# A change to a kernel

A Trainium2 kernel in raw Bass. Each change is traced through the code before it is run; then its result is given, and at the end why.

## The inputs

From the reference program:

~~~python
D_MODEL = 1024
BATCH = 1
SEQ = 128
DEPTH = 2
DEC_BATCH = 1
DEC_SEQ = 256
PAST_LEN = 128
GRID_W = 64
N_EVEN = (DEPTH + 1) // 2
N_ODD = DEPTH // 2
H_RET = 4
RET_DK = 128
RET_DV = 128
RET_W = H_RET * RET_DV
RET_CHUNK = 128
H_DIFF = 4
DIFF_QK = 64
DIFF_V = 128
DIFF_W = H_DIFF * DIFF_V
Q_BLOCK = 128
ROPE_BASE = 10000.0
HY_BANDS = 16
HY_EMB = 1 + 2 * HY_BANDS
HY_FH = 64
HY_DECAY_TARGET = 1e-2
HY_FAST = 0.3
HY_SLOW = 1.5
HY_SHIFT = 0.05
N_EXPERTS = 16
N_GROUPS = 4
TOP_K = 2
D_FF_EXPERT = 512
ALPHA = (2 * DEPTH) ** 0.25
BETA = (8 * DEPTH) ** -0.25
LN_EPS = 1e-5
kernel_name = 'hybrid_retention_diffattn_hyena_moe_diffusion_step'
~~~

The reference program's inputs, by name, type and shape:

~~~text
x_prompt: float32 [1, 128, 1024]
x_sample: float32 [1, 256, 1024]
cache_diff_k: float32 [1, 1, 128, 4, 128]
cache_diff_v: float32 [1, 1, 128, 4, 128]
state_ret_fwd: float32 [1, 1, 4, 128, 128]
state_ret_bwd: float32 [1, 1, 4, 128, 128]
c: float32 [1, 1024]
c_ctx: float32 [1024]
ada_w: float32 [2, 1024, 6144]
ada_b: float32 [2, 6144]
ln_w: float32 [2, 2, 1024]
ln_b: float32 [2, 2, 1024]
ev_w_in: float32 [1, 1024, 3584]
ev_w_out: float32 [1, 1024, 1024]
ret_decay_fwd: float32 [1, 4]
ret_decay_bwd: float32 [1, 4]
ret_gn_w: float32 [1, 512]
diff_lambda: float32 [1, 4, 64]
diff_subln_w: float32 [1, 128]
hy_w_in: float32 [1, 1024, 3072]
hy_conv_w: float32 [1, 3, 3072]
hy_conv_b: float32 [1, 3072]
hy_ffn_w1: float32 [1, 33, 64]
hy_ffn_b1: float32 [1, 64]
hy_ffn_w2: float32 [1, 64, 64]
hy_ffn_b2: float32 [1, 64]
hy_ffn_w3: float32 [1, 64, 2048]
hy_freq: float32 [1, 64]
hy_filter_bias: float32 [1, 1024]
hy_w_out: float32 [1, 1024, 1024]
router_w: float32 [1024, 16]
router_bias: float32 [16]
moe_w_gate: float32 [2, 16, 1024, 512]
moe_w_up: float32 [2, 16, 1024, 512]
moe_w_down: float32 [2, 16, 512, 1024]
~~~

## The kernel

This version passes the check below. Parts that the changes do not touch are left out, as marked.

~~~python
import math
from contextlib import ExitStack
import concourse.bass as bass
from concourse import mybir
import numpy as np
F32 = mybir.dt.float32
I32 = mybir.dt.int32
ACT = mybir.ActivationFunctionType
ALU = mybir.AluOpType
AX = mybir.AxisListType.X
P = 128
D = 1024
KT = D // P
NT = 3
T = NT * P
CTX = P
H = 4
EV_CHUNKS = 7
NE = 16
NG = 4
FT = 4
BLK = 32
HALF = 256
MAX_BLOCKS = NE + 2 * T // BLK
HY_T = 24
FH = 64
EMB = 33
ALPHA = 4 ** 0.25
EPS = 1e-5
LAM_INIT = 0.8 - 0.6 * math.exp(0.0)
QK_SCALE = 64 ** -0.5
BIG = 1e30
ROUND = 1.5 * 2.0 ** 23
TWO_PI_HI = 6.28125
TWO_PI_LO = 2 * math.pi - 6.28125
RING = 6
MOE_RING = 9
CHUNK = 4096
STAGING = RING - 1
ADA_ORDER = [(0, 0), (0, 1), (0, 3), (0, 2), (0, 4), (0, 5), (1, 0), (1, 1), (1, 2), (1, 3), (1, 4), (1, 5)]
COLUMN_PAIRS = [p for p in ADA_ORDER if p[1] not in (2, 5)]
GATE_PAIRS = [p for p in ADA_ORDER if p[1] in (2, 5)]
def pair_chunks(layer, q):
    return [("ada", layer, 2 * q), ("ada", layer, 2 * q + 1)]
def matrix_chunks(name, first, last):
    return [(name, 0, c) for c in range(first, last)]
BEFORE = (pair_chunks(0, 0) + pair_chunks(0, 1) + matrix_chunks("ev_in", 0, 3) + pair_chunks(0, 3) + matrix_chunks("ev_in", 3, 7)
          + pair_chunks(0, 2) + pair_chunks(0, 4) + pair_chunks(0, 5) + matrix_chunks("ev_out", 0, 2))
BETWEEN = (pair_chunks(1, 0) + pair_chunks(1, 1) + pair_chunks(1, 2) + pair_chunks(1, 3) + matrix_chunks("hy_in", 0, 6)
# ... lines 50 to 53 left out
CHUNKS = MOE1 + 3 * NE
def ring_slots():
    slots = [(i + 4) % STAGING for i in range(len(BEFORE))] + [i % MOE_RING for i in range(3 * NE)]
    slots += [(i + 3) % STAGING for i in range(len(BETWEEN) - 5)] + [0, 1, 2, 3, 4] + [i % MOE_RING for i in range(3 * NE)]
    seen = [0] * MOE_RING
    held, full, before = [None] * MOE_RING, [], []
    for n, slot in enumerate(slots):
        seen[slot] += 1
        full.append(16 * seen[slot])
        before.append(held[slot])
        held[slot] = n
    return slots, full, before
SLOT, FULL, PREVIOUS = ring_slots()
K_ID, K_TRI, K_ONE, K_KEYG, K_KEYE, K_WF, K_LEFT, K_J, K_SIDE = 0, 128, 256, 384, 388, 404, 407, 408, 409
K_N = 473
M_RELF, M_RELB, M_MF, M_MB, M_XI, M_XB, M_RC, M_RS, M_DC, M_DS = (
    0, 128, 256, 384, 512, 640, 768, 1024, 1280, 1408)
M_N = 1536
DFT_N = 1280
def constants():
    i = np.arange(P)
    keep = np.zeros((P, K_N))
    keep[:, K_ID:K_ID + P] = np.eye(P)
    keep[:, K_TRI:K_TRI + P] = i[:, None] < i[None, :]
    keep[:, K_ONE:K_ONE + P] = 1
    keep[:, K_KEYG:K_KEYG + NG] = NG - np.arange(NG)
    keep[:, K_KEYE:K_KEYE + NE] = NE - np.arange(NE)
    n_ctx, n_smp = 2 * CTX - 1, 2 * (T - CTX) - 1
    keep[:, K_WF] = np.where(i == 0, 1, 2) / n_ctx
    keep[:, K_WF + 1] = np.where(i == 0, 1, 2) / n_smp
    keep[:, K_WF + 2] = 2 / n_smp
    keep[:, K_LEFT] = P - 1 - i
    keep[:, K_J] = i
    for side in range(2):
        for s in range(BLK):
            keep[[2 * side * BLK + s, (2 * side + 1) * BLK + s], K_SIDE + side * BLK + s] = 1
    mix = np.zeros((P, M_N))
    rel = i[None, :] - i[:, None]
    scale = P ** -0.5
    mix[:, M_RELF:M_RELF + P] = np.maximum(rel, 0)
    mix[:, M_RELB:M_RELB + P] = np.maximum(-rel, 0)
    mix[:, M_MF:M_MF + P] = (rel >= 0) * scale
    mix[:, M_MB:M_MB + P] = (rel <= 0) * scale
    mix[:, M_XI:M_XI + P] = i[None, :] + 1
    mix[:, M_XB:M_XB + P] = P - i[None, :]
    for tile in range(2):
        t = np.arange(tile * P, tile * P + P)
        for width, c0, s0 in ((128, M_RC, M_RS), (64, M_DC, M_DS)):
            quarter = width // 4
            inv = (10000.0 ** (-np.arange(quarter, dtype=np.float32) / quarter)).astype(np.float32)
            for a, pos in enumerate((t // 64, t % 64)):
                ang = (pos[:, None].astype(np.float32) * inv[None, :]).astype(np.float64)
                for two in range(2):
                    at = tile * width + (2 * a + two) * quarter
                    mix[:, c0 + at:c0 + at + quarter] = np.cos(ang)
                    mix[:, s0 + at:s0 + at + quarter] = np.sin(ang) * (1 if two else -1)
    dft = np.zeros((P, DFT_N))
    for n, base, tiles in ((n_ctx, 0, 1), (n_smp, 256, 2)):
# ... lines 112 to 129 left out
def trunk_program(nc, a, out):
    ctx = ExitStack()
    with ctx:
        def sb(name, shape, dt=F32):
            return ctx.enter_context(nc.sbuf_tensor(name, shape, dt))
        def sem(name):
            return ctx.enter_context(nc.semaphore(name))
        ring = sb("ring", [P, RING, CHUNK])
# ... lines 138 to 140 left out
        keep = sb("keep", [P, K_N])
# ... lines 142 to 145 left out
        bank = [ctx.enter_context(nc.psum_tensor(f"bank{i}", [P, 512], F32))[:, :] for i in range(8)]
        slots = nc.dram_tensor("slot_rows", [(MAX_BLOCKS + 2) * BLK, D], F32).ap()
        gates = nc.dram_tensor("gate_rows", [2, 2, 2, D], F32).ap()
        def at(off, *dims, rows=P, src=arena):
            n = math.prod(dims)
            v = src[0:rows, off:off + n]
            if len(dims) == 2:
                return v.rearrange("p (a b) -> p a b", b=dims[1])
            if len(dims) == 3:
                return v.rearrange("p (a b c) -> p a b c", b=dims[1], c=dims[2])
            return v
        top = [0]
        def tiny(*dims, rows=P):
            off = top[0]
            top[0] += math.prod(dims)
            return at(off, *dims, rows=rows, src=small)
        ident = keep[:, K_ID:K_ID + P]
        tri = keep[:, K_TRI:K_TRI + P]
        ones = keep[:, K_ONE:K_ONE + P]
        sides = keep[:, K_SIDE:K_SIDE + 2 * BLK]
        xf = x[:, :, :].rearrange("p t d -> p (t d)")
        hf = hT[:, :, :].rearrange("p k t -> p (k t)")
        router_w = tiny(KT, NE)
        router_b = tiny(NE)
        condT = tiny(KT * 2 + 32)
        modT = tiny(48, 2)
        gn_w = tiny(512)
        lam_in = tiny(4, 64)
        subln = tiny(P)
# ... lines 175 to 191 left out
        QR, KR, VR, GR, QD, KD, VD = range(EV_CHUNKS)
# ... lines 193 to 202 left out
        s_out = at(18432, 2, H, P)
        zeros = at(18432, D, rows=BLK)
        decay_bwd = s1[:, 0]
        qrT = at(0, H, T, src=hf)
        krT = at(1536, H, T, src=hf)
        rope_tmp = at(0, 512, src=xf)
        qxi = at(0, 4, H, P, src=xf)
        kz23 = at(2048, 2, 512, src=xf)
        ck_raw = at(2560, 512, src=xf)
        probs = at(0, 2, 2, 384, src=xf)
        adiff = at(1536, 2, 384, src=xf)
        adT = at(2304, 2, 384, src=xf)
        h_tok = at(0, NT, D)
        slot_in = at(3072, HALF)
        slot_inT = at(3328, 2, 4, BLK)
        gu_rows = at(3584, 512)
        silu_g = at(4096, FT, BLK)
        act_T = at(4224, FT, BLK)
        slot_out = at(4352, HALF)
        SPARE = 7168
        picked = at(8192, NT, 2, D)
        x0T = at(0, KT, T)
        ufT = at(3072, KT, T)
        u_tok = at(6144, NT, 512)
        win = [at(7680, NT, 512), at(0, NT, 512, src=hf)]
        hsd = at(9216, 2, NT, 512)
        spec = at(12288, 2, NT, 512)
        prod = at(15360, 4, 512)
        w3 = [at(12288, 2, 512, rows=FH), at(1536, 2, 512, rows=FH, src=hf)]
        vT = at(15360, 2, T)
        dft = at(17408, DFT_N)
        feat = at(18688, T, rows=EMB)
        arg = at(16384, T, rows=FH)
        turns = at(16768, T, rows=FH)
        sinT = at(19072, T, rows=FH)
        w1 = at(9216, FH, rows=EMB)
        w2 = at(9344, FH, rows=FH)
        xf_rows = hf.rearrange("p (t d) -> p t d", t=NT)
        LN_AT = [(0, at(4096, NT, D)), (14336, None), (3072, xf_rows), (14336, None)]
        R0 = 4608
        def rt(k, *dims):
            return at(R0 + 48 * k, *dims)
# ... lines 245 to 281 left out
        cT_mm, cT_act, cT_dve = sem("cT_mm"), sem("cT_act"), sem("cT_dve")
        mix_mm = [sem("mix_mm0"), sem("mix_mm1")]
        ln_in, ln_var, ln_sd, ln_rstd, ln_nrm, ln_w, x_rdy = [sem(n) for n in (
            "ln_in", "ln_var", "ln_sd", "ln_rstd", "ln_nrm", "ln_w", "x_ready")]
        x_again = sem("x_again")
        rlog_mm, rscore, htok_mm, htok_act = [sem(n) for n in ("rlog_mm", "rscore", "htok_mm", "htok_act")]
        mask_rdy, pos_mm, table_rdy, idx_rdy, zero_rdy, zeroed, scattered, ln_first = [sem(n) for n in (
            "mask_ready", "pos_mm", "table_ready", "idx_ready", "zero_ready", "zeroed", "scattered", "rows_scaled")]
        MS = [{n: sem(f"{n}_{layer}") for n in (
            "row_in", "rowT_mm", "rowT", "gu_mm", "gu_out", "guT_mm", "silu", "act", "down_mm", "slot_evac",
            "slot_stored")} for layer in range(2)]
        fmm, farg, fsin = sem("filter_mm"), sem("filter_arg"), sem("filter_sin")
        hyc_mm, hyc = sem("hycols_mm"), sem("hycols")
        hy_mm, hy_act, hy_dve = sem("hy_mm"), sem("hy_act"), sem("hy_dve")
        taps_in = [sem("taps_in0"), sem("taps_in1")]
        dft_in = sem("dft_in")
        tap_mm, tap_dve, sp_mm, sp_act, ut_mm, ut_act, us_mm, us_dve, inv_mm, inv_dve = [sem(n) for n in (
            "tap_mm", "tap_dve", "spec_mm", "spec_act", "ut_mm", "ut_act", "us_mm", "us_dve", "inv_mm", "inv_dve")]
        lnrow_in = sem("lnrow_in")
# ... lines 301 to 306 left out
        OUT_DMAS = 4
        def cols(w, c):
            return w[:, c * 512:(c + 1) * 512].rearrange("(k p) n -> p k n", p=P)
        def chunk_of(n):
            return BEFORE[n] if n < MOE0 else BETWEEN[n - HYBRID1]
        def chunk_at(*what):
            return BEFORE.index(what) if what in BEFORE else HYBRID1 + BETWEEN.index(what)
        def chunk_src(n):
            name, layer, c = chunk_of(n)
            return cols(a[{"ada": "ada_w", "ev_in": "ev_w_in", "ev_out": "ev_w_out", "hy_in": "hy_w_in", "hy_out": "hy_w_out"}[name]][layer], c)
        def used(n):
            name, layer, c = chunk_of(n)
            if name == "ada":
                return ada_mm, ADA_ORDER.index((layer, c // 2)) + 1
            if name == "ev_in":
                return proj_mm, NT * (c + 1)
            if name == "hy_in":
                return hy_mm, 4 * (c + 1)
            return mix_mm[0 if name == "ev_out" else 1], NT * (c + 1)
        def full(n):
            return ring_full[SLOT[n]], FULL[n]
        def slot_of(n):
            s = SLOT[n]
            return ring[:, s, :] if s < RING else at(SPARE + (s - RING) * CHUNK, CHUNK)
        def slot8(n):
            return slot_of(n).rearrange("p (k n) -> p k n", k=KT)
        def slot4(n):
            return slot_of(n).rearrange("p (k n) -> p k n", k=FT)
        def expert_matrix(sp, layer, e, s, j):
            src = a[("moe_w_gate", "moe_w_up", "moe_w_down")[j]][layer].rearrange("e d f -> (e d) f")
            rows = D if j < 2 else 512
            src = src[bass.ds(e * rows, rows), :].rearrange("(p k) n -> p k n" if j < 2 else "(k p) n -> p k n", p=P)
            dst = slot8(s + j) if j < 2 else slot4(s + j)
            sp.dma_start(dst, src).then_inc(ring_full[SLOT[s + j]], 16)
        block = ctx.enter_context(nc.Block())
        def counter(eng, name, value):
            reg = eng.alloc_register(name)
            eng.reg_mov(reg, value)
            return reg
        def wait_counted(eng, semaphore, reg, step):
            eng.wait_ge(semaphore, reg)
            eng.reg_add(reg, reg, step)
        def ln_rows(pool, n):
            off = LN_AT[n][0]
            l, s = n // 2, n % 2
            g = at(off, 2, D)
            pool.wait_ge(gate_out[n], 64)
            for group in range(2):
                pool.dma_start(g[:, group, :], gates[l, s, group:group + 1, :].to_broadcast([P, D])).then_inc(lnrow_in, 16)
            pool.dma_start(at(off + 2 * D, D), a["ln_w"][l, s:s + 1, :].to_broadcast([P, D])).then_inc(lnrow_in, 16)
            pool.dma_start(at(off + 3 * D, D), a["ln_b"][l, s:s + 1, :].to_broadcast([P, D])).then_inc(lnrow_in, 16)
        def ln_sum(n, t):
            r = LN_AT[n][1]
            return picked[:, t, 0, :] if r is None else r[:, t, :]
        def pool_ln(pool, n):
            b = at(LN_AT[n][0] + 3 * D, D)
            pool.wait_ge(ln_w, n + 1)
            pool.tensor_tensor(x[:, 0, :], ln_sum(n, 0), b, ALU.add).then_inc(x_rdy, 1)
        def pool_gates(pool, n):
            l, q = GATE_PAIRS[n]
            pool.wait_ge(mod_row, ADA_ORDER.index((l, q)) + 1)
            for j in range(4):
                pool.dma_start(gates[l, n % 2, :, j * HALF:j * HALF + HALF],
                               mod_rows[q][j * 32:j * 32 + 2, :]).then_inc(gate_out[n], 16)
        def pool_moe(pool, l):
            S = MS[l]
# ... lines 373 to 383 left out
            def row_quarters(block):
                pool.dma_start(slot_in, slots[bass.ds(block * BLK, BLK), :].rearrange("s (q c) -> (s q) c", q=4)).then_inc(S["row_in"], 16)
            row_quarters(0)
            with pool.Fori(1, blocks + 1) as b:
                pool.wait_ge(S["rowT_mm"], b)
                row_quarters(b)
            before_last = pool.value_load(table[0:1, NE - 1:NE], min_val=NE - 1, max_val=MAX_BLOCKS)
            pool.wait_ge(S["down_mm"], before_last)
            pool.tensor_tensor(idle, wsel[:, 0, 0:1], wsel[:, 0, 0:1], ALU.add).then_inc(idle_set, 1)
            pool.wait_ge(idle_set, 2 * l + 1)
            ln_rows(pool, 2 * l + 1)
            pool.wait_ge(S["row_in"], blocks * 16 + 16)
            pool.wait_ge(S["slot_stored"], blocks * 64 + 64)
            pool.wait_ge(S["rowT"], blocks + 1)
            pool.tensor_tensor(idle, wsel[:, 0, 0:1], wsel[:, 0, 0:1], ALU.add).then_inc(idle_set, 1)
            pool.wait_ge(idle_set, 2 * l + 2)
            for t in range(NT):
                for r in range(2):
                    pool.indirect_dma_start(picked[:, t, r, :], None, slots[:, :],
                                            bass.IndirectOffsetOnAxis(ap=idx[:, r * NT + t:r * NT + t + 1], axis=0)).then_inc(gathered[t], 16)
        def hy_half_loads(pool, half):
            for k in range(2):
                pool.dma_start(w3[half][:, k, :], a["hy_ffn_w3"][0][:, k * D + half * 512:k * D + half * 512 + 512]).then_inc(taps_in[half], 16)
            pool.dma_start(win[half], a["c_win"][:, half * 512:half * 512 + 512].rearrange("(t p) n -> p t n", p=P)).then_inc(taps_in[half], 16)
        ROPED = (QR, KR, QD, KD)
        def act_proj_count(c):
            return sum(1 if k in ROPED else NT for k in range(c + 1))
        def dve_proj_count(c):
            return sum(2 if k in ROPED else 0 for k in range(c + 1))
        def act_ada(act, l, q, b):
            act.wait_ge(ada_mm, ADA_ORDER.index((l, q)) + 1)
            act.activation(mod_rows[q], b[:, 0:HALF], ACT.Copy).then_inc(mod_row, 1)
        def pe_condition(pe):
            pe.wait_ge(cond_act, 1)
            pe.transpose(bank[7][:, 0:16], cond_rows, ident[0:16, 0:16]).then_inc(condT_mm, 1)
            pe.wait_ge(condT_rdy, 1)
# ... lines 420 to 432 left out
        def pe_ada_columns(pe, l, q, b):
            pe.wait_ge(mod_row, ADA_ORDER.index((l, q)) + 1)
            for j in range(2):
                last = pe.transpose(b[:, j * P:(j + 1) * P], mod_rows[q][:, j * P:(j + 1) * P], ident)
            last.then_inc(modT_mm, 1)
        def dve_ada_columns(dve, l, q, b):
            dve.wait_ge(modT_mm, COLUMN_PAIRS.index((l, q)) + 1)
            src = b[:, 0:2 * P].rearrange("p (j o s) -> p o j s", j=2, o=4)[:, :, :, 0:2]
            dst = modT[:, 8 * q:8 * q + 8, :].rearrange("p (o j) g -> p o j g", o=4)
            if q in (0, 3):
                dve.tensor_copy(dst, src).then_inc(modT_rdy, 1)
            else:
                dve.tensor_scalar(dst, src, 1.0, None, ALU.add).then_inc(modT_rdy, 1)
        def pe_modulate(pe, m):
            for k in range(KT):
                if k >= 4:
                    pe.wait_ge(hT_dve if k % 2 else hT_act, 4 * m + (k - 4) // 2 + 1)
                for t in range(NT):
                    if k == 0 and m > 0:
                        pe.wait_ge(x_rdy, NT * (m - 1) + t + 1)
                    last = pe.transpose(bank[3 + k % 4][:, t * P:(t + 1) * P], x[:, t, k * P:(k + 1) * P], ident)
                last.then_inc(xT_mm, 1)
# ... lines 455 to 472 left out
        QKT = [(QR, qrT), (KR, krT), (QD, qdT), (KD, kdT)]
# ... lines 474 to 529 left out
            def to_keys(u):
                t = u // H
                pe.wait_ge(dcomb, u + 1)
                if u >= 1:
                    pe.wait_ge(daT, u)
                for j in range(1 if t == 0 else 3):
                    last = pe.transpose(bank[4][:, j * P:(j + 1) * P], adiff[:, u % 2, j * P:(j + 1) * P], ident)
                last.then_inc(daT_mm, 1)
            def values(u):
                t, h = divmod(u, H)
                pe.wait_ge(daT, u + 1)
                vs = [proj[:, 0, VD]] if t == 0 else [proj[:, 1, VD], proj[:, 2, VD], cv.rearrange("p h e -> p (h e)")]
                for j, v in enumerate(vs):
                    last = pe.matmul(bank[5 + t][:, h * P:(h + 1) * P], adT[:, u % 2, j * P:(j + 1) * P], v[:, h * P:(h + 1) * P],
                                     start=j == 0, stop=j == len(vs) - 1)
                last.then_inc(dpv_mm, 1)
# ... lines 546 to 572 left out
        def pe_output(pe, n0, src, done):
            for half in range(2):
                pe.wait_ge(*full(n0 + half))
                for t in range(NT):
                    for k in range(KT):
                        last = pe.matmul(bank[2 * t + half], src[:, k, t * P:(t + 1) * P], slot8(n0 + half)[:, k, :],
                                         start=k == 0, stop=k == KT - 1)
                    last.then_inc(done, 1)
        def pe_moe(pe, l, first):
            S = MS[l]
# ... lines 583 to 601 left out
                last = pe.matmul(bank[6][:, NT * NE:(NT + 1) * NE], ones, mask[:, s, :], start=s == 0, stop=s == NT - 1)
            last.then_inc(pos_mm, 1)
            pe.wait_ge(htok_act, 6 * (l + 1))
            pe.wait_ge(table_rdy, l + 1)
            def rows_to_channels():
                wait_counted(pe, S["row_in"], rows_due, 16)
                for j in range(2):
                    last = pe.transpose(bank[0][:, j * P:(j + 1) * P], slot_in[:, j * P:(j + 1) * P], ident)
                last.then_inc(S["rowT_mm"], 1)
            def gate_and_up(s, half, pair):
                for side, w in enumerate((slot8(s), slot8(s + 1))):
                    for odd in range(2):
                        tile = 2 * side + odd
                        last = pe.matmul(bank[1 + half][tile * BLK:(tile + 1) * BLK, 0:HALF], slot_inT[:, odd, pair, :],
                                         w[:, 2 * pair + odd, half * HALF:(half + 1) * HALF], start=pair == 0, stop=pair == 3)
                return last
            def features(b, half):
                pe.wait_ge(S["gu_out"], b * 2 + (half + 1))
                for f in range(2):
                    at_f = half * HALF + f * P
                    last = pe.matmul(bank[3 + half][:, f * 2 * BLK:(f + 1) * 2 * BLK], gu_rows[:, at_f:at_f + P], sides, start=True, stop=True)
                last.then_inc(S["guT_mm"], 1)
            def down(s, f):
                for q in range(4):
                    last = pe.matmul(bank[5][q * BLK:(q + 1) * BLK, 0:HALF], act_T[:, f, :],
                                     slot4(s + 2)[:, f, q * HALF:(q + 1) * HALF], start=f == 0, stop=f == FT - 1)
                return last
            def block_of_expert(b, s, down_due):
                pe.wait_ge(S["rowT"], b + 1)
                for pair in range(4):
                    last = gate_and_up(s, 0, pair)
                last.then_inc(S["gu_mm"], 1)
                gate_and_up(s, 1, 0)
                gate_and_up(s, 1, 1)
                features(b, 0)
                gate_and_up(s, 1, 2)
                gate_and_up(s, 1, 3).then_inc(S["gu_mm"], 1)
                rows_to_channels()
                features(b, 1)
                pe.wait_ge(S["act"], b * 2 + 1)
                pe.wait_ge(S["slot_evac"], b + 1)
                pe.wait_ge(full(s + 2)[0], down_due)
                down(s, 0)
                down(s, 1)
                pe.wait_ge(S["act"], b * 2 + 2)
                down(s, 2)
                down(s, 3).then_inc(S["down_mm"], 1)
            rows_due = counter(pe, f"rows_due{l}", 16)
            weights_due = [counter(pe, f"weights_due{l}{j}", full(first + j)[1]) for j in range(MOE_RING)]
            def expert(e, begin, end):
                for j in range(2):
                    wait_counted(pe, full(first + 3 * e + j)[0], weights_due[3 * e + j], 16)
                with pe.Fori(begin, end) as b:
                    block_of_expert(b, first + 3 * e, weights_due[3 * e + 2])
                pe.reg_add(weights_due[3 * e + 2], weights_due[3 * e + 2], 16)
            def last_expert(n, begin, end):
                for j in range(2):
                    pe.wait_ge(*full(n + j))
                with pe.Fori(begin, end) as b:
                    block_of_expert(b, n, full(n + 2)[1])
# ... lines 662 to 668 left out
            blocks = pe.value_load(table[0:1, NE:NE + 1], min_val=NE, max_val=MAX_BLOCKS)
            pe.wait_ge(S["rowT"], blocks + 1)
            pe.wait_ge(S["slot_evac"], blocks + 1)
        def pe_hyena(pe):
            pe.wait_ge(hT_act, 4 * 3)
            pe.wait_ge(hT_dve, 4 * 3)
            for c in range(HY_T):
# ... lines 676 to 679 left out
                if c == 2:
                    pe.wait_ge(dft_in, 16 * 4)
                    pe.matmul(bank[7][0:FH, 0:T], w1, feat, start=True, stop=True).then_inc(fmm, 1)
                if c == 5:
                    pe.wait_ge(fsin, 1)
                    pe.matmul(bank[7][0:FH, 0:T], w2, sinT, start=True, stop=True).then_inc(fmm, 1)
                for k in range(KT):
                    last = pe.matmul(bank[c % 3][:, 0:T], slot8(n)[:, k, (c % 4) * P:(c % 4 + 1) * P], hT[:, k, :],
# ... lines 688 to 691 left out
            def taps(u):
                pe.wait_ge(taps_in[u // NT], 16 * 3)
                for semaphore, value in tap_banks_read[u]:
                    pe.wait_ge(semaphore, value)
                for r in range(2):
                    last = pe.matmul(bank[tap_bank(u) + r], sinT[:, u % NT * P:(u % NT + 1) * P], w3[u // NT][:, r, :],
                                     start=True, stop=True)
                last.then_inc(tap_mm, 1)
            tap_banks_read = [[], [], [(tap_dve, 1)], [(us_dve, 2)], [(us_dve, 3), (inv_dve, 4)], [(tap_dve, 4)]]
            def input_to_tokens(half):
                if half:
                    pe.wait_ge(ut_act, NT)
                for t in range(NT):
                    for j in range(4):
                        last = pe.transpose(bank[4 + t][:, j * P:(j + 1) * P], ufT[:, 4 * half + j, t * P:(t + 1) * P], ident)
                    last.then_inc(ut_mm, 1)
# ... lines 708 to 757 left out
        def tap_bank(u):
            return 2 * (u % 2)
        def us_bank(m):
            return 2 * (m % 2)
        def inv_bank(u):
            return 0 if u % 2 else 7
        last_dft = [None]
        def pe_dft(pe, o, src, m, comp):
            if m == 0:
                last_dft[0] = pe.matmul(o, dft[:, comp * P:(comp + 1) * P], src[:, 0, :], start=True, stop=True)
                return
            for t in range(2):
                off = 256 + (comp * 2 + t) * 256 + (m - 1) * P
                last_dft[0] = pe.matmul(o, dft[:, off:off + P], src[:, 1 + t, :], start=t == 0, stop=t == 1)
        KZ = [(proj[:, 1, KD, :], 0), (proj[:, 2, KD, :], 0), (kz23[:, 0, :], 1), (kz23[:, 1, :], 2)]
        MIX_DMAS = 3
        ZERO_STEP = 6
        ZERO_DMAS = (MAX_BLOCKS + 2) // ZERO_STEP
        CONST_ALL = 16 * 6
        def chain(eng, s, count):
            def link(ins):
                count[0] += 1
                ins.then_inc(s, 1)
                eng.wait_ge(s, count[0])
            return link
        def filter_sine(act, i):
            act.wait_ge(farg, i + 1)
            act.activation(sinT, arg, ACT.Sin).then_inc(fsin, 1)
        def hy_dst(c):
            return x0T[:, c, :] if c < 8 else ufT[:, c - 8, :] if c < 16 else vT[:, c % 2, :]
        def mod_cols(m):
            sh = 24 * (m % 2)
            return (lambda k, g: modT[:, sh + 8 + k, g:g + 1]), (lambda k, g: modT[:, sh + k, g:g + 1])
        def act_modulate(act, m):
            scale, shift = mod_cols(m)
            act.wait_ge(modT_rdy, 2 * (m + 1))
            for k in range(0, KT, 2):
                act.wait_ge(xT_mm, KT * m + k + 1)
                for g, ts in enumerate((slice(0, P), slice(P, T))):
                    last = act.activation(hT[:, k, ts], bank[3 + k % 4][:, ts], ACT.Identity, bias=shift(k, g), scale=scale(k, g))
                last.then_inc(hT_act, 1)
        def dve_modulate(dve, m):
            scale, shift = mod_cols(m)
            dve.wait_ge(modT_rdy, 2 * (m + 1))
            for k in range(1, KT, 2):
                dve.wait_ge(xT_mm, KT * m + k + 1)
                for g, ts in enumerate((slice(0, P), slice(P, T))):
                    last = dve.tensor_scalar(hT[:, k, ts], bank[3 + k % 4][:, ts], scale(k, g), shift(k, g), ALU.mult, ALU.add)
                last.then_inc(hT_dve, 1)
# ... lines 807 to 828 left out
            def gated_half(t, half):
                hs = slice(half * 512, half * 512 + 512)
                return dve.tensor_tensor(ln_sum(n, t)[:, hs], bank[2 * t + half], g[:, 0 if t == 0 else 1, hs], ALU.mult)
# ... lines 832 to 859 left out
            def centre(t):
                dve.wait_ge(ln_var, NT * n + t + 1)
                link(dve.scalar_tensor_tensor(ln_sum(n, t), ln_sum(n, t), mv[:, t, 0:1], w, ALU.subtract, ALU.mult))
            def rescale(t):
                dve.wait_ge(ln_sd, NT * n + t + 1)
                link(dve.reciprocal(rstd[:, t:t + 1], sd[:, t:t + 1]))
                dve.wait_ge(x_rdy, NT * n + t)
                dve.scalar_tensor_tensor(x[:, t, :], ln_sum(n, t), rstd[:, t:t + 1], b, ALU.mult, ALU.add).then_inc(x_rdy, 1)
# ... lines 868 to 874 left out
        def act_moe(act, l):
            S = MS[l]
            act.wait_ge(rlog_mm, l + 1)
            act.activation(score.rearrange("p t e -> p (t e)"), bank[7][:, 0:NT * NE], ACT.Sigmoid).then_inc(rscore, 1)
            for u in range(6):
                act.wait_ge(htok_mm, 6 * l + u + 1)
                act.activation(h_tok[:, u // 2, :].rearrange("p (k j s) -> p j s k", k=KT, j=KT)[:, u % 2 * 4:u % 2 * 4 + 4],
                               bank[u].rearrange("p (j s k) -> p j s k", j=4, k=KT), ACT.Copy).then_inc(htok_act, 1)
            act.wait_ge(table_rdy, l + 1)
            act.sem_inc(S["slot_stored"], 64)
            blocks = act.value_load(table[0:1, NE:NE + 1], min_val=NE, max_val=MAX_BLOCKS)
            with act.Fori(0, blocks) as b:
                for half in range(2):
                    act.wait_ge(S["guT_mm"], b * 2 + (half + 1))
                    act.activation(silu_g[:, 2 * half:2 * half + 2, :],
                                   bank[3 + half][:, 0:4 * BLK].rearrange("p (f s) -> p f s", f=2)[:, :, 0:BLK],
                                   ACT.Silu).then_inc(S["silu"], 1)
                act.wait_ge(S["slot_evac"], b + 2)
                for q in range(4):
                    act.dma_start(slots[bass.ds(b * BLK, BLK), q * HALF:(q + 1) * HALF], slot_out[q * BLK:(q + 1) * BLK, :]).then_inc(S["slot_stored"], 16)
            act.wait_ge(S["down_mm"], blocks)
        def dve_moe(dve, link, l):
            S = MS[l]
            dve.wait_ge(rscore, l + 1)
            dve.wait_ge(router_in, 32)
            link(dve.tensor_tensor(sel, score, router_b.rearrange("p (o e) -> p o e", o=1).to_broadcast([P, NT, NE]), ALU.add))
# ... lines 901 to 908 left out
            def first_max(o, src, key, n):
                link(dve.tensor_reduce(rmx, src, AX, ALU.max))
                mb = rmx.rearrange("p (t o) -> p t o", o=1).to_broadcast([P, NT, n])
                link(dve.tensor_tensor(o, src, mb, ALU.is_equal))
                link(dve.tensor_tensor(o, o, key.rearrange("p (o e) -> p o e", o=1).to_broadcast([P, NT, n]), ALU.mult))
                link(dve.tensor_reduce(rmx, o, AX, ALU.max))
                link(dve.tensor_tensor(o, o, mb, ALU.is_equal))
# ... lines 916 to 936 left out
            for m in range(2, T // BLK):
                link(dve.scalar_tensor_tensor(nblk[:, 0, :], tot, float(m * BLK), nblk[:, 0, :], ALU.is_gt, ALU.add))
            cur, nxt = 0, 1
            for step in (1, 2, 4, 8):
# ... lines 941 to 947 left out
            pos = bank[6][:, 0:NT * NE].rearrange("p (t e) -> p t e", e=NE)
            link(dve.scalar_tensor_tensor(soff, b3, float(BLK), pos, ALU.mult, ALU.add))
            for r, oh in enumerate((oh0, oh1)):
                link(dve.tensor_tensor(eq, oh, soff, ALU.mult))
                link(dve.tensor_reduce(slot_f[:, r, :], eq, AX, ALU.add))
                dve.tensor_copy(idx[:, r * NT:(r + 1) * NT], slot_f[:, r, :]).then_inc(idx_rdy, 1)
            dve.wait_ge(table_rdy, l + 1)
            blocks = dve.value_load(table[0:1, NE:NE + 1], min_val=NE, max_val=MAX_BLOCKS)
            def rows_in():
                return dve.tensor_copy(slot_inT, bank[0][:, 0:HALF].rearrange("p (j s q) -> p j q s", j=2, q=4)).then_inc(S["rowT"], 1)
            def rows_out(b, half):
                dve.wait_ge(S["gu_mm"], b * 2 + (half + 1))
                dve.tensor_copy(gu_rows[:, half * HALF:(half + 1) * HALF], bank[1 + half][:, 0:HALF]).then_inc(S["gu_out"], 1)
            def gated(b, half):
                up = bank[3 + half][:, 0:4 * BLK].rearrange("p (f s) -> p f s", f=2)[:, :, BLK:2 * BLK]
                dve.wait_ge(S["silu"], b * 2 + (half + 1))
                dve.tensor_tensor(act_T[:, 2 * half:2 * half + 2, :], silu_g[:, 2 * half:2 * half + 2, :], up, ALU.mult).then_inc(S["act"], 1)
            dve.sem_inc(S["slot_evac"], 1)
            dve.wait_ge(S["rowT_mm"], 1)
            rows_in()
            with dve.Fori(0, blocks) as b:
                rows_out(b, 0)
                gated(b, 0)
                rows_out(b, 1)
                dve.wait_ge(S["rowT_mm"], b + 2)
                rows_in()
                gated(b, 1)
                dve.wait_ge(S["down_mm"], b + 1)
                dve.wait_ge(S["slot_stored"], b * 64 + 64)
                dve.tensor_copy(slot_out, bank[5][:, 0:HALF]).then_inc(S["slot_evac"], 1)
        @block.sync
        def _(sp):
            for dst, src in ((cond_rows[0:8, :], a["c_ctx"].rearrange("(k p) -> k p", p=P)),
                             (cond_rows[8:16, :], a["c"][0].rearrange("(k p) -> k p", p=P)), (keep[:, :], a["c_keep"])):
                sp.dma_start(dst, src).then_inc(first_in, 16)
            sp.wait_ge(bias_zero, 1)
            sp.dma_start(ada_bias[0:24, :], a["ada_b"].rearrange("l (c n) -> (l c) n", n=512)).then_inc(first_in, 16)
            def load(n):
                before = PREVIOUS[n]
                if before is not None and MOE0 <= before < HYBRID1:
                    expert_through(0, (before - MOE0) // 3, (before - MOE0) % 3)
                elif before is not None:
                    sp.wait_ge(*used(before))
                sp.dma_start(slot8(n), chunk_src(n)).then_inc(ring_full[SLOT[n]], 16)
            def expert_through(layer, e, j):
                ends = sp.value_load(table[0:1, bass.ds(e + 1, 1)], min_val=1, max_val=MAX_BLOCKS)
                if j < 2:
                    sp.wait_ge(MS[layer]["gu_mm"], ends * 2)
                else:
                    sp.wait_ge(MS[layer]["down_mm"], ends)
            def load_moe(layer, first):
                for e in (0, 2, 1):
                    if e == 2 and layer == 0:
                        sp.wait_ge(cT_mm, KT)
                        sp.wait_ge(out_done, 16 * OUT_DMAS)
                    if e == 2 and layer == 1:
                        sp.wait_ge(inv_dve, KT)
                    for j in range(3):
                        n = first + 3 * e + j
                        if SLOT[n] == STAGING:
                            sp.wait_ge(modT_mm, 4 * (layer + 1))
                            sp.wait_ge(gate_out[2 * layer], 64)
                            sp.wait_ge(gate_out[2 * layer + 1], 64)
                        elif SLOT[n] < STAGING:
                            sp.wait_ge(*used(PREVIOUS[n]))
                        expert_matrix(sp, layer, e, first + 3 * e, j)
                sp.wait_ge(table_rdy, layer + 1)
                def next_expert(e, group):
                    for j in range(3):
                        if j != 1:
                            expert_through(layer, e - 3, j)
                        expert_matrix(sp, layer, e, first + 3 * group, j)
                with sp.Fori(1, NE // 3) as three:
                    for group in range(3):
                        next_expert(three * 3 + group, group)
                next_expert(NE - 1, 0)
# ... lines 1024 to 1029 left out
            for t in range(NT):
                sp.wait_ge(x_rdy, 3 * NT + t + 1)
                sp.dma_start(out[0][0] if t == 0 else out[1][0, (t - 1) * P:t * P, :], x[:, t, :]).then_inc(x_out, 16)
            sp.wait_ge(x_out, 16 * NT)
            sp.wait_ge(out_done, 16 * OUT_DMAS)
        @block.gpsimd
        def gpsimd_program(pool):
# ... lines 1037 to 1046 left out
            for b in range(0, MAX_BLOCKS + 2, ZERO_STEP):
                pool.dma_start(rows[:, b:b + ZERO_STEP, :],
                               zeros.rearrange("p (o n) -> p o n", o=1).to_broadcast([BLK, ZERO_STEP, D])).then_inc(zeroed, 16)
            pool.wait_ge(xT_mm, KT)
            pool.dma_start(ck_raw, a["cache_diff_k"][0, 0].rearrange("t h d -> t (h d)")).then_inc(ck_in, 16)
# ... lines 1052 to 1116 left out
        def scalar_program(act):
# ... lines 1118 to 1125 left out
            act.wait_ge(first_in, 16 * 4)
            act.activation(cond_rows, cond_rows, ACT.Silu).then_inc(cond_act, 1)
            act.dma_start(x[:, 0, :], a["x_prompt"][0]).then_inc(x_in, 16)
            act.dma_start(x[:, 1:3, :], a["x_sample"][0].rearrange("(t p) d -> p t d", p=P)).then_inc(x_in, 16)
# ... lines 1130 to 1154 left out
            for c in range(EV_CHUNKS):
                for t in range(1 if c in ROPED else NT):
                    act.wait_ge(proj_mm, NT * c + t + 1)
                    act.activation(proj[:, t, c, :], bank[3 * (c % 2) + t], ACT.Silu if c == GR else ACT.Copy).then_inc(proj_act, 1)
                if c == 2:
                    act_ada(act, 0, 3, bank[6])
# ... lines 1161 to 1173 left out
            def exps(u):
                t = u // H
                n = P if t == 0 else 3 * P
                act.wait_ge(dmax, u + 1)
                if u >= 2:
                    act.wait_ge(dcomb, u - 1)
                for r in range(2):
                    last = act.activation(probs[:, u % 2, r, 0:n], bank[2 * (u % 2) + r][:, 0:n], ACT.Exp,
                                          bias=nmx[:, u, r:r + 1], scale=QK_SCALE, accum_out=ssum[:, u, r:r + 1])
                last.then_inc(dexp, 1)
# ... lines 1184 to 1220 left out
            for half in range(2):
# ... lines 1222 to 1225 left out
                for m in range(NT):
                    for comp in range(2):
                        act.wait_ge(sp_mm, 2 * (NT * half + m) + comp + 1)
                        act.activation(spec[:, comp, m, :], bank[2 + comp], ACT.Copy, scale=keep[:, K_WF + m:K_WF + m + 1]).then_inc(sp_act, 1)
            act_ln(act, 2)
            act_modulate(act, 3)
# ... lines 1232 to 1331 left out
            def row_max(u):
                n = P if u < H else 3 * P
                dve.wait_ge(dsc_mm, u + 1)
                for r in range(2):
                    last = dve.tensor_reduce(mx[:, u, r:r + 1], bank[2 * (u % 2) + r][:, 0:n], AX, ALU.max)
                link(last)
                dve.tensor_scalar(nmx[:, u, :], mx[:, u, :], -QK_SCALE, None, ALU.mult).then_inc(dmax, 1)
            def combine(u):
                n = P if u < H else 3 * P
                dve.wait_ge(dexp, u + 1)
                link(dve.reciprocal(rsum[:, u, :], ssum[:, u, :]))
                link(dve.tensor_scalar(rsum[:, u, 1:2], rsum[:, u, 1:2], lam[:, 0:1], None, ALU.mult))
                if u >= 2:
                    dve.wait_ge(daT_mm, u - 1)
                link(dve.tensor_scalar(adiff[:, u % 2, 0:n], probs[:, u % 2, 1, 0:n], rsum[:, u, 1:2], None, ALU.mult))
                dve.scalar_tensor_tensor(adiff[:, u % 2, 0:n], probs[:, u % 2, 0, 0:n], rsum[:, u, 0:1], adiff[:, u % 2, 0:n],
                                         ALU.mult, ALU.add).then_inc(dcomb, 1)
# ... lines 1349 to 1384 left out
            def filter_argument(i):
                dve.wait_ge(fmm, i + 1)
                if i:
                    dve.wait_ge(fsin, 1)
                link(dve.tensor_scalar(arg, bank[7][0:FH, 0:T], ffn_cols[:, 1 + i:2 + i], ffn_cols[:, 0:1], ALU.add, ALU.mult))
                link(dve.tensor_scalar(turns, arg, 1 / (2 * math.pi), ROUND, ALU.mult, ALU.add))
                link(dve.tensor_scalar(turns, turns, ROUND, None, ALU.subtract))
                link(dve.scalar_tensor_tensor(arg, turns, -TWO_PI_HI, arg, ALU.mult, ALU.add))
                link(dve.scalar_tensor_tensor(arg, turns, -TWO_PI_LO, arg, ALU.mult, ALU.add))
                dve.tensor_scalar(arg, arg, 3.1415925, -3.1415925, ALU.min, ALU.max).then_inc(farg, 1)
# ... lines 1395 to 1456 left out
_INS = ['x_prompt', 'x_sample', 'cache_diff_k', 'cache_diff_v', 'state_ret_fwd', 'state_ret_bwd', 'c', 'c_ctx',
# ... lines 1458 to 1461 left out
_OUTS = [(1, 128, 1024), (1, 256, 1024), (1, 1, 128, 4, 128), (1, 1, 128, 4, 128), (1, 1, 4, 128, 128), (1, 1, 4, 128, 128)]
def kernel(**inputs):
# ... lines 1464 to 1467 left out
    for name, value in [(n, inputs[n]) for n in _INS] + list(constants().items()):
        v = np.ascontiguousarray(value)
        arrays[f"in_{name}_dram"] = v
        args[name] = nc.dram_tensor(f"in_{name}_dram", v.shape, mybir.dt.from_np(v.dtype), kind="ExternalInput").ap()
    outs = [nc.dram_tensor(f"out_{i}_dram", shape, F32, kind="ExternalOutput").ap() for i, shape in enumerate(_OUTS)]
# ... lines 1473 to 1476 left out
~~~

## The check

Each version is built for the chip and then run in the instruction-level simulator with its race detector on. The run must end, and the outputs must be finite and agree with the reference within bounds. A version can fail by a data race, a semaphore race, a deadlock, NaN or inf, wrong values, a read of memory that it has not written, or a refusal by the build. The simulator fills memory that was never written with NaN and refuses most reads of bytes that still belong to an earlier tile. The race detector takes semaphore waits and drains, with what follows from them, as order. Queue order serves between TensorE's matmuls and transposes, except in the row-tile case below; on another engine it does not order a compute instruction's write after an earlier compute instruction's read, whatever the distance. It also counts as data races, when nothing orders them, two engines on one PSUM bank and 32-partition quadrant, reads included; two matmuls from different row tiles of one tiling mode into one bank and quadrant; and two Pool instructions in which different Q7 cores both read or both write the same 16 partitions, the cores being counted from each operand's start partition. A wait on an engine's compute instruction covers its earlier compute instructions. Most reads of SBUF or PSUM bytes last written under another tensor's name are refused, padding included.

## Change 1, to the kernel above

~~~diff
--- before.py
+++ after.py
@@ -64,8 +64,8 @@
         held[slot] = n
     return slots, full, before
 SLOT, FULL, PREVIOUS = ring_slots()
-K_ID, K_TRI, K_ONE, K_KEYG, K_KEYE, K_WF, K_LEFT, K_J, K_SIDE = 0, 128, 256, 384, 388, 404, 407, 408, 409
-K_N = 473
+K_ID, K_TRI, K_ONE, K_KEYG, K_KEYE, K_WF, K_LEFT, K_J = 0, 128, 256, 384, 388, 404, 407, 408
+K_N = 409
 M_RELF, M_RELB, M_MF, M_MB, M_XI, M_XB, M_RC, M_RS, M_DC, M_DS = (
     0, 128, 256, 384, 512, 640, 768, 1024, 1280, 1408)
 M_N = 1536
@@ -84,9 +84,6 @@
     keep[:, K_WF + 2] = 2 / n_smp
     keep[:, K_LEFT] = P - 1 - i
     keep[:, K_J] = i
-    for side in range(2):
-        for s in range(BLK):
-            keep[[2 * side * BLK + s, (2 * side + 1) * BLK + s], K_SIDE + side * BLK + s] = 1
     mix = np.zeros((P, M_N))
     rel = i[None, :] - i[:, None]
     scale = P ** -0.5
@@ -162,7 +159,6 @@
         ident = keep[:, K_ID:K_ID + P]
         tri = keep[:, K_TRI:K_TRI + P]
         ones = keep[:, K_ONE:K_ONE + P]
-        sides = keep[:, K_SIDE:K_SIDE + 2 * BLK]
         xf = x[:, :, :].rearrange("p t d -> p (t d)")
         hf = hT[:, :, :].rearrange("p k t -> p (k t)")
         router_w = tiny(KT, NE)
@@ -215,8 +211,8 @@
         h_tok = at(0, NT, D)
         slot_in = at(3072, HALF)
         slot_inT = at(3328, 2, 4, BLK)
-        gu_rows = at(3584, 512)
-        silu_g = at(4096, FT, BLK)
+        silu_g = at(3584, FT, BLK)
+        act_rows = at(3712, FT, BLK)
         act_T = at(4224, FT, BLK)
         slot_out = at(4352, HALF)
         SPARE = 7168
@@ -288,7 +284,7 @@
         mask_rdy, pos_mm, table_rdy, idx_rdy, zero_rdy, zeroed, scattered, ln_first = [sem(n) for n in (
             "mask_ready", "pos_mm", "table_ready", "idx_ready", "zero_ready", "zeroed", "scattered", "rows_scaled")]
         MS = [{n: sem(f"{n}_{layer}") for n in (
-            "row_in", "rowT_mm", "rowT", "gu_mm", "gu_out", "guT_mm", "silu", "act", "down_mm", "slot_evac",
+            "row_in", "rowT_mm", "rowT", "gu_mm", "silu", "gated", "act", "down_mm", "slot_evac",
             "slot_stored")} for layer in range(2)]
         fmm, farg, fsin = sem("filter_mm"), sem("filter_arg"), sem("filter_sin")
         hyc_mm, hyc = sem("hycols_mm"), sem("hycols")
@@ -332,10 +328,14 @@
             return slot_of(n).rearrange("p (k n) -> p k n", k=KT)
         def slot4(n):
             return slot_of(n).rearrange("p (k n) -> p k n", k=FT)
+        def pair_of(n):
+            s = SLOT[n]
+            two = ring[:, s:s + 2, :].rearrange("p w c -> p (w c)") if s < RING else at(SPARE + (s - RING) * CHUNK, 2 * CHUNK)
+            return two.rearrange("p (w k n) -> p w k n", w=2, k=KT)
         def expert_matrix(sp, layer, e, s, j):
             src = a[("moe_w_gate", "moe_w_up", "moe_w_down")[j]][layer].rearrange("e d f -> (e d) f")
             rows = D if j < 2 else 512
-            src = src[bass.ds(e * rows, rows), :].rearrange("(p k) n -> p k n" if j < 2 else "(k p) n -> p k n", p=P)
+            src = src[bass.ds(e * rows, rows), :].rearrange("(p k) n -> p k n", p=P)
             dst = slot8(s + j) if j < 2 else slot4(s + j)
             sp.dma_start(dst, src).then_inc(ring_full[SLOT[s + j]], 16)
         block = ctx.enter_context(nc.Block())
@@ -608,19 +608,12 @@
                 for j in range(2):
                     last = pe.transpose(bank[0][:, j * P:(j + 1) * P], slot_in[:, j * P:(j + 1) * P], ident)
                 last.then_inc(S["rowT_mm"], 1)
-            def gate_and_up(s, half, pair):
-                for side, w in enumerate((slot8(s), slot8(s + 1))):
-                    for odd in range(2):
-                        tile = 2 * side + odd
-                        last = pe.matmul(bank[1 + half][tile * BLK:(tile + 1) * BLK, 0:HALF], slot_inT[:, odd, pair, :],
-                                         w[:, 2 * pair + odd, half * HALF:(half + 1) * HALF], start=pair == 0, stop=pair == 3)
+            def gate_and_up(s, k):
+                both = pair_of(s)
+                for q in range(4):
+                    last = pe.matmul(bank[1][q * BLK:(q + 1) * BLK, 0:HALF], slot_inT[:, k % 2, k // 2, :],
+                                     both[:, :, k, q * P:(q + 1) * P], start=k == 0, stop=k == KT - 1)
                 return last
-            def features(b, half):
-                pe.wait_ge(S["gu_out"], b * 2 + (half + 1))
-                for f in range(2):
-                    at_f = half * HALF + f * P
-                    last = pe.matmul(bank[3 + half][:, f * 2 * BLK:(f + 1) * 2 * BLK], gu_rows[:, at_f:at_f + P], sides, start=True, stop=True)
-                last.then_inc(S["guT_mm"], 1)
             def down(s, f):
                 for q in range(4):
                     last = pe.matmul(bank[5][q * BLK:(q + 1) * BLK, 0:HALF], act_T[:, f, :],
@@ -628,16 +621,10 @@
                 return last
             def block_of_expert(b, s, down_due):
                 pe.wait_ge(S["rowT"], b + 1)
-                for pair in range(4):
-                    last = gate_and_up(s, 0, pair)
+                for k in range(KT):
+                    last = gate_and_up(s, k)
                 last.then_inc(S["gu_mm"], 1)
-                gate_and_up(s, 1, 0)
-                gate_and_up(s, 1, 1)
-                features(b, 0)
-                gate_and_up(s, 1, 2)
-                gate_and_up(s, 1, 3).then_inc(S["gu_mm"], 1)
                 rows_to_channels()
-                features(b, 1)
                 pe.wait_ge(S["act"], b * 2 + 1)
                 pe.wait_ge(S["slot_evac"], b + 1)
                 pe.wait_ge(full(s + 2)[0], down_due)
@@ -884,11 +871,8 @@
             act.sem_inc(S["slot_stored"], 64)
             blocks = act.value_load(table[0:1, NE:NE + 1], min_val=NE, max_val=MAX_BLOCKS)
             with act.Fori(0, blocks) as b:
-                for half in range(2):
-                    act.wait_ge(S["guT_mm"], b * 2 + (half + 1))
-                    act.activation(silu_g[:, 2 * half:2 * half + 2, :],
-                                   bank[3 + half][:, 0:4 * BLK].rearrange("p (f s) -> p f s", f=2)[:, :, 0:BLK],
-                                   ACT.Silu).then_inc(S["silu"], 1)
+                act.wait_ge(S["gu_mm"], b + 1)
+                act.activation(silu_g, bank[1][:, 0:P].rearrange("p (r f) -> p f r", f=FT), ACT.Silu).then_inc(S["silu"], 1)
                 act.wait_ge(S["slot_evac"], b + 2)
                 for q in range(4):
                     act.dma_start(slots[bass.ds(b * BLK, BLK), q * HALF:(q + 1) * HALF], slot_out[q * BLK:(q + 1) * BLK, :]).then_inc(S["slot_stored"], 16)
@@ -955,23 +939,22 @@
             blocks = dve.value_load(table[0:1, NE:NE + 1], min_val=NE, max_val=MAX_BLOCKS)
             def rows_in():
                 return dve.tensor_copy(slot_inT, bank[0][:, 0:HALF].rearrange("p (j s q) -> p j q s", j=2, q=4)).then_inc(S["rowT"], 1)
-            def rows_out(b, half):
-                dve.wait_ge(S["gu_mm"], b * 2 + (half + 1))
-                dve.tensor_copy(gu_rows[:, half * HALF:(half + 1) * HALF], bank[1 + half][:, 0:HALF]).then_inc(S["gu_out"], 1)
             def gated(b, half):
-                up = bank[3 + half][:, 0:4 * BLK].rearrange("p (f s) -> p f s", f=2)[:, :, BLK:2 * BLK]
-                dve.wait_ge(S["silu"], b * 2 + (half + 1))
-                dve.tensor_tensor(act_T[:, 2 * half:2 * half + 2, :], silu_g[:, 2 * half:2 * half + 2, :], up, ALU.mult).then_inc(S["act"], 1)
+                up = bank[1][:, P:2 * P].rearrange("p (r f) -> p f r", f=FT)[:, 2 * half:2 * half + 2, :]
+                two = slice(2 * half, 2 * half + 2)
+                dve.tensor_tensor(act_rows[:, two, :], silu_g[:, two, :], up, ALU.mult).then_inc(S["gated"], 1)
+                dve.wait_ge(S["gated"], b * 2 + (half + 1))
+                dve.transpose(act_T[:, two, :].rearrange("p f s -> p (f s)"),
+                              act_rows[:, two, :].rearrange("p f s -> p (f s)")).then_inc(S["act"], 1)
             dve.sem_inc(S["slot_evac"], 1)
             dve.wait_ge(S["rowT_mm"], 1)
             rows_in()
             with dve.Fori(0, blocks) as b:
-                rows_out(b, 0)
+                dve.wait_ge(S["silu"], b + 1)
                 gated(b, 0)
-                rows_out(b, 1)
+                gated(b, 1)
                 dve.wait_ge(S["rowT_mm"], b + 2)
                 rows_in()
-                gated(b, 1)
                 dve.wait_ge(S["down_mm"], b + 1)
                 dve.wait_ge(S["slot_stored"], b * 64 + 64)
                 dve.tensor_copy(slot_out, bank[5][:, 0:HALF]).then_inc(S["slot_evac"], 1)
@@ -992,7 +975,7 @@
             def expert_through(layer, e, j):
                 ends = sp.value_load(table[0:1, bass.ds(e + 1, 1)], min_val=1, max_val=MAX_BLOCKS)
                 if j < 2:
-                    sp.wait_ge(MS[layer]["gu_mm"], ends * 2)
+                    sp.wait_ge(MS[layer]["gu_mm"], ends)
                 else:
                     sp.wait_ge(MS[layer]["down_mm"], ends)
             def load_moe(layer, first):
~~~

### Trace

1. The hunks, in order.
   - `K_SIDE` goes, `K_N` becomes 409, and the `sides` fill and view go.
   - Arena views: `gu_rows` goes, `silu_g` moves to 3584, and `act_rows` is new at 3712.
   - Semaphores: `gu_out` and `guT_mm` go, `gated` comes.
   - `pair_of` is new. The down weights load as "(p k) n".
   - PE: `gate_and_up(s, k)` writes only `bank[1]`; `features` goes (banks 3, 4); `gu_mm` rises once per block.
   - ACT: one Silu from `bank[1]`.
   - DVE: `rows_out` goes, `gated` now multiplies and transposes, and `rows_in` follows both halves.
   - SP: `expert_through` waits for `ends` instead of `ends * 2`.

2. Does `pair_of` always see two adjacent slots? MoE slots are `i % MOE_RING` with i = 3e, so s is 0, 3 or 6; expert 15 has 45 % 9 = 0.
   - s = 0 gives ring slots 0, 1 and s = 3 gives 3, 4.
   - s = 6 gives arena 7168 to 15360, the same bytes as `slot_of` 6 and 7 (7168 and 11264).
   - The split w=2, k=8 leaves n = 512, as in `slot8`. Gate is w = 0 and up is w = 1.
   - Both slots are awaited in `expert` (`for j in range(2): wait_counted`) and in `last_expert`.

3. Is the matmul legal? The stationary operand `slot_inT[:, k % 2, k // 2, :]` is [128, 32]. The moving operand `both[:, :, k, q*P:(q+1)*P]` is [128, 2, 128], 256 columns with steps 4096 and 1.
   - The output is [32, 256] at partition 32q. The free count matches, and 256 fp32 fit one bank.
   - The output view has one free dim where the moving view has two; both are plain step/count patterns along a partition. No printed line shows a builder rule against this.

4. Accumulation flags: k = 0 starts each of the four quadrants, and k = 1..7 accumulate. The PSUM page of the Trainium skill says a first matmul clears the bank only on the quadrants it writes, so the start at q = 1 leaves q = 0 intact. Gate and up form one group per quadrant, so no second start falls inside it. All four use the whole contraction dim, hence one row tile and no row-tile collision.

5. Does k still pair the right rows? The old code paired `slot_inT[:, odd, pair]` with `w[:, 2*pair+odd]`. The new one uses k%2 = odd and k//2 = pair with index k. At k = 5 both give odd 1, pair 2. The sum over odd, formerly made through `sides`, now happens in PSUM.

6. Feature order. `bank[1][32q+s, n]` is gate feature 128q+n of row s; column 128+n is up.
   - "p (r f) -> p f r" with f = 4 puts n = 4r+f at `silu_g[32q+s, f, r]`, and `up` uses the same view.
   - The multiply shapes are all [128, 2, 32].
   - The VectorE page of the Trainium skill says its transpose works on independent 32×32 blocks. For [128, 64] that gives `act_T[32q+r, f, s] = act_rows[32q+s, f, r]`.
   - With p = 32q+r, the feature is 128q+4r+f = 4p+f.
   - "(p k) n" with 512 rows puts weight row 4p+k at [p, k], and `down` uses `slot4(s + 2)[:, f, ...]`. These agree. Sample: q=1, r=2, f=3 gives feature 139; p = 34, 4·34+3 = 139.

7. Are the operands legal? Silu reads fp32 PSUM and writes SBUF. The multiply has one SBUF and one PSUM input. The transpose is SBUF to SBUF with both dims multiples of 32. All start at partition 0.

8. Block 0 in order.
   - DVE raises `slot_evac` to 1, copies the rows, and `rowT` is 1. PE runs 32 matmuls and `gu_mm` becomes 1.
   - ACT waits `b + 1` = 1 and `silu` becomes 1. DVE waits 1, multiplies half 0, waits `gated` 1, transposes, `act` 1; half 1 gives `gated` 2, `act` 2.
   - Meanwhile PE runs `rows_to_channels`, whose input Pool starts on `rowT_mm` 1, giving `rowT_mm` 2. PE then waits `act` 1, `slot_evac` 1 and `act` 2, and `down_mm` becomes 1.
   - DVE after `act` 2 waits `rowT_mm` 2, runs `rows_in` (`rowT` 2), then waits `down_mm` 1 and `slot_stored` 64 (from `act.sem_inc`), and evacuates (`slot_evac` 2). ACT waits 2 and stores.
   - No wait in this round depends on a later one.

9. Block 10 and the last. `gu_mm` 11, `silu` 11, `gated` 21 and 22, `act` 21 and 22, `rowT_mm` 12, `down_mm` 11, `slot_evac` 12 all match their waits. At the last block, Pool's loop to `blocks + 1` has supplied the spare row load, and PE's final `rowT` and `slot_evac` at `blocks + 1` are met. Each count has one engine raising it, apart from the unchanged initial increments.

10. Can PE overwrite `bank[1]` while ACT or DVE reads it? Before block b+1, PE passed `wait_ge(S["act"], b * 2 + 2)`. That transpose follows the half 1 multiply through `gated`, and the multiplies follow `silu` b+1. So both readers are finished. ACT and DVE do not overlap either: DVE starts after `silu`, and ACT's next read needs `gu_mm` b+2. During DVE's reads PE touches bank 0, then bank 5 after `act` 2b+1.

11. Write after read in SBUF, where DVE and ACT queue order does not count.
   - `act_rows`: the transpose of block b raises `act`, PE waits, `down_mm` b+1 follows, and DVE waits for it before block b+1.
   - `act_T`: PE's reads end at `down_mm` b+1, awaited likewise.
   - `silu_g`: ACT rewrites it after `gu_mm` b+2, behind PE's wait on `act` 2b+2.
   - `slot_inT`: `rows_in` waits `rowT_mm` b+2, issued by PE after the block's matmuls, and a wait covers earlier ones.

12. Are the moved arena bytes free? `silu_g` is 3584–3712 and `act_rows` 3712–3840, inside the old `gu_rows`; `act_T` starts at 4224 and `h_tok` ends at 3072.
   - The writer of 3584 is now ACT. In layer 0 the LN row 3072–4096 is read by Pool and DVE before `x_rdy`, which `pe_modulate` awaits, and ACT's write is behind `gu_mm`.
   - In layer 1 the LN gate rows at 3072–5120 are likewise consumed before `x_rdy`.
   - After layer 0, `ufT` reuses these bytes behind PE's final `slot_evac` wait.

13. Bank entry and exit: `bank[1]` is last read by ACT for `h_tok`, covered by `htok_act` 6·(l+1). On leaving, PE's `act` wait covers it before hyena writes banks 0–2.

14. Weight reuse: `expert_through` with `gu_mm` ≥ `ends` means every block through that expert has read gate and up; old counts were two per block. Slot j = 1 is refilled after the j = 0 wait, and both are read by the same matmuls. A value still doubled would have hung; the printed function is changed.

15. Removed names: the printed lines no longer hold `gu_out`, `guT_mm`, `sides` or `K_SIDE`. Parts of pe_moe, dve_moe and pool_moe are left out, and nothing is guessed there. The `c_keep` array and tile both take `K_N`.

16. Weighing: no fault was found. The riskiest new access is PE's rewrite of the single `bank[1]` after two engines read it, closed by `pe.wait_ge(S["act"], b * 2 + 2)` together with the `gated` wait. The feature order closes as 4p+f on both sides. Residual doubt lies in the builder's view of the two-dim moving operand. The forecast is a pass.

Verdict before the run: it passes the check (chance of passing: 88 in 100).

### Result

The version passed the check. It also gave the right result on a Trainium2 chip.

## Why change 1 passed

A near version failed with a data race:

~~~text
PsumBankConflict: PSUM bank conflict (core 0): DVE READ(bank1) and the earlier Activation READ(bank1) both use PSUM bank 1, partitions 0-31, and nothing orders them: the earlier instruction is Activation instruction #141 and engine DVE is only synchronized with Activation instructions through #140.
Prior Instruction I-3680 : ACT Activation out=[dt.float32@arena_set+3648:[[19456, 128], [1, 64]]] in=[dt.float32@bank1_set+2:[[512, 128], [1, 2], [4, 32]], 0, 1, 0] func=ActivationFunctionType.Silu  update:S[silu_0]++1
[cut]
~~~

From that version to this one:

~~~diff
--- before.py
+++ after.py
@@ -873,8 +873,5 @@
             with act.Fori(0, blocks) as b:
                 act.wait_ge(S["gu_mm"], b + 1)
-                for half in range(2):
-                    act.activation(silu_g[:, 2 * half:2 * half + 2, :],
-                                   bank[1][:, 0:P].rearrange("p (r f) -> p f r", f=FT)[:, 2 * half:2 * half + 2, :],
-                                   ACT.Silu).then_inc(S["silu"], 1)
+                act.activation(silu_g, bank[1][:, 0:P].rearrange("p (r f) -> p f r", f=FT), ACT.Silu).then_inc(S["silu"], 1)
                 act.wait_ge(S["slot_evac"], b + 2)
                 for q in range(4):
@@ -946,5 +943,4 @@
                 up = bank[1][:, P:2 * P].rearrange("p (r f) -> p f r", f=FT)[:, 2 * half:2 * half + 2, :]
                 two = slice(2 * half, 2 * half + 2)
-                dve.wait_ge(S["silu"], b * 2 + (half + 1))
                 dve.tensor_tensor(act_rows[:, two, :], silu_g[:, two, :], up, ALU.mult).then_inc(S["gated"], 1)
                 dve.wait_ge(S["gated"], b * 2 + (half + 1))
@@ -955,4 +951,5 @@
             rows_in()
             with dve.Fori(0, blocks) as b:
+                dve.wait_ge(S["silu"], b + 1)
                 gated(b, 0)
                 gated(b, 1)
~~~

The risky place is `bank[1]`. Gate (columns 0 to 127) and up (128 to 255) now share one bank in all four quadrants, and two engines read it: ACT for Silu, DVE for the `up` operand. The PSUM page of the Trainium skill says two engines may not access one bank and quadrant at once, reads included, even at disjoint columns; the check counts the same.

In the passing version one Silu covers all of `silu_g` and raises `silu` once per block. `dve.wait_ge(S["silu"], b + 1)` stands before both `gated` halves, so DVE first reads the bank when ACT's only read of that block is complete. ACT's next read needs `gu_mm` at b + 2. PE reaches that only after `pe.wait_ge(S["act"], b * 2 + 2)`, behind both DVE multiplies.

The near version issued two Silus. DVE's half 0 waited only for `b * 2 + 1`, the first, and then read `bank[1]` while the second could still be reading it. The message shows this: the unordered Activation instruction #141 writes at `arena_set+3648`, which is 3584 + 64, the second half of `silu_g`, and DVE is synchronized only through #140. Data dependence alone was satisfied; the bank rule was not.

The trace in hindsight. The forecast was right. Step 10 decided it: "ACT and DVE do not overlap either: DVE starts after `silu`, and ACT's next read needs `gu_mm` b+2." That is the separation the near version lacked. The last step named PE's rewrite of the bank as the riskiest access; the ACT and DVE reads were the place that actually broke. The recounted feature order, 4p+f with sample 139, holds, as do the semaphore counts at blocks 0 and 10. The pass settles the doubt about the two-dim moving operand against a one-dim output. Step 12's ordering of the arena bytes rests partly on left-out lines of the LN and MoE code.

To carry over. When a change puts operands of two engines into one PSUM bank, check that each engine's wait covers all of the other's reads of that bank and quadrant, at any columns, and not only the read that produced its data.
